# A change to a kernel

A Trainium2 kernel in Tile. Each change is traced through the code before it is run; then its result is given, and at the end why.

## The inputs

From the reference program:

~~~python
D_MODEL = 1024
BATCH = 1
SEQ = 512
DEPTH = 2
CHUNK = 64
N_MIXERS = 2
GLA_HEADS = 4
GLA_DK = D_MODEL // 2
GLA_DV = D_MODEL
GLA_DK_HEAD = GLA_DK // GLA_HEADS
GLA_DV_HEAD = GLA_DV // GLA_HEADS
GLA_GATE_RANK = 16
GLA_GATE_TAU = 16.0
GLA_IN_WIDTH = 2 * GLA_DK + 2 * GLA_DV + GLA_GATE_RANK
ATT_HEADS = 16
ATT_HEAD_DIM = D_MODEL // ATT_HEADS
LEFT_CHUNKS = 8
BAND = (LEFT_CHUNKS + 1) * CHUNK
MAX_REL = 128
N_REL = 2 * MAX_REL + 1
D_FF = 4 * D_MODEL
DEEPNORM_ALPHA = (2.0 * DEPTH) ** 0.25
DEEPNORM_BETA = (8.0 * DEPTH) ** -0.25
LN_EPS = 1e-5
RMS_EPS = 1e-6
NEG_INF = -1e30
N_GLA_LAYERS = (DEPTH + 1) // 2
N_ATT_LAYERS = DEPTH // 2
kernel_name = "hybrid_gla_chunkattn_deepnorm_adaln"
_drawn_inputs = setup_inputs
def setup_inputs(seed: int = 0) -> dict:
    key = jax.random.key(seed)
    ks = jax.random.split(key, 16)
    nrm = lambda k, shape, s: jax.random.normal(k, shape, jnp.float32) * s
    D = D_MODEL
    return {
        "x": nrm(ks[0], (BATCH, SEQ, D), 1.0),
        "c": nrm(ks[1], (BATCH, D), 1.0),
        "w_ada": nrm(ks[2], (DEPTH, D, 6 * D), 0.1 * D ** -0.5),
        "b_ada": nrm(ks[3], (DEPTH, 6 * D), 0.02),
        "ln_g": 1.0 + nrm(ks[4], (DEPTH, 2, D), 0.02),
        "ln_b": nrm(ks[5], (DEPTH, 2, D), 0.02),
        "gla_w_in": nrm(ks[6], (N_GLA_LAYERS, D, GLA_IN_WIDTH), D ** -0.5),
        "gla_w_gk2": nrm(ks[7], (N_GLA_LAYERS, GLA_GATE_RANK, GLA_DK), GLA_GATE_RANK ** -0.5),
        "gla_b_gk": nrm(ks[8], (N_GLA_LAYERS, GLA_DK), 0.1),
        "gla_g_norm": 1.0 + nrm(ks[9], (N_GLA_LAYERS, GLA_HEADS, GLA_DV_HEAD), 0.02),
        "gla_w_out": nrm(ks[10], (N_GLA_LAYERS, GLA_DV, D), DEEPNORM_BETA * GLA_DV ** -0.5),
        "att_w_in": nrm(ks[11], (N_ATT_LAYERS, D, 3 * D), D ** -0.5),
        "att_b_in": nrm(ks[12], (N_ATT_LAYERS, 3 * D), 0.02),
        "att_rel_bias": nrm(ks[13], (N_ATT_LAYERS, ATT_HEADS, N_REL), 0.2),
        "att_w_out": nrm(ks[14], (N_ATT_LAYERS, D, D), DEEPNORM_BETA * D ** -0.5),
        "ff_w1": nrm(jax.random.fold_in(ks[15], 0), (DEPTH, D, D_FF), D ** -0.5),
        "ff_w2": nrm(jax.random.fold_in(ks[15], 1), (DEPTH, D_FF, D), DEEPNORM_BETA * D_FF ** -0.5),
    }
def setup_inputs(seed=0):
    import zlib
    import numpy as np
    out = dict(_drawn_inputs(seed))
    spreads = {}
    factors = {'gla_b_gk': 6.713, 'gla_g_norm': 8.0, 'att_b_in': 7.867, 'att_rel_bias': 7.52}
    for name, (base, spread) in spreads.items():
        noise = np.random.default_rng([zlib.crc32(name.encode()), seed]).standard_normal(out[name].shape)
        drawn = base * np.exp(spread * noise) if base else spread * noise
        out[name] = __import__('jax').numpy.asarray(drawn.astype(out[name].dtype))
    for name, factor in factors.items():
        out[name] = (out[name] * factor).astype(out[name].dtype)
    return out
~~~

## The kernel

This version passes the check below. Parts that the changes do not touch are left out, as marked.

~~~python
from contextlib import ExitStack
import concourse.bass as bass
import concourse.tile as tile
import concourse.bass_isa as bass_isa
from concourse import mybir
from concourse.masks import make_identity
from concourse._compat import with_exitstack
F32 = mybir.dt.float32
F32R = mybir.dt.float32r
U32 = mybir.dt.uint32
AF = mybir.ActivationFunctionType
ALU = mybir.AluOpType
P = 128
D = 1024
S = 512
KT = D // P
HT = S // 2
ALPHA = 4.0 ** 0.25
LN_EPS = 1e-5
RMS_EPS = 1e-6
NEG = -1e30
TAU = 16.0
C_ADA = 0
C_LNG = 96
C_LNB = 128
C_BGK = 160
C_GN = 164
C_BQ = 172
C_BK = 180
N_COL = 188
SH1, SC1, G1, SH2, SC2, G2 = range(6)
class InOrder:
    def __init__(self, tc, eng):
        self.tc, self.eng, self.prev = tc, eng, None
    def __getattr__(self, name):
        f = getattr(self.eng, name)
        def g(*a, **k):
            r = f(*a, **k)
            i = getattr(r, "ins", None)
            if i is not None:
                if self.prev is not None:
                    self.tc.add_manual_dep(i, self.prev.name,
                                           mybir.DependencyInfo(mybir.DependencyClass.NoSync, mybir.DependencyReason.DATA),
                                           reason="order")
                self.prev = i
            return r
        return g
@with_exitstack
def trunk(ctx, tc, xT, c, ada, cols, gk1, gk2, w_qk, w_v, w_g, w_go, a_qk, a_v, a_bv, a_tab,
          a_win, a_o, f1, f2, out):
    nc = tc.nc
    V, A, G, T = (InOrder(tc, e) for e in (nc.vector, nc.scalar, nc.gpsimd, nc.tensor))
    const = ctx.enter_context(tc.tile_pool(name="const", bufs=1))
    xpool = ctx.enter_context(tc.tile_pool(name="xpool", bufs=1))
    act = ctx.enter_context(tc.tile_pool(name="act", bufs=26))
    rawp = ctx.enter_context(tc.tile_pool(name="rawp", bufs=5))
    wp = ctx.enter_context(tc.tile_pool(name="wp", bufs=4))
    psp = ctx.enter_context(tc.tile_pool(name="psp", bufs=8, space=bass.MemoryType.PSUM))
    out_k = out.rearrange("(k p) s -> p k s", p=P)
    uid = [0]
    def nm(s):
        uid[0] += 1
        return f"{s}{uid[0]}"
    def bank():
        return psp.tile([P, S], F32, tag="ps", name=nm("ps"))
    def act_r():
        return act.tile([P, 2, S], F32R, tag="act", name=nm("ar"))
    def act_f():
        return act.tile([P, 2, S], F32, tag="act", name=nm("af"))
    def tt(eng, o, a, b, op):
        eng.tensor_tensor(out=o, in0=a, in1=b, op=op)
    def stt(o, a, s, b, op0, op1):
        V.scalar_tensor_tensor(out=o, in0=a, scalar=s, in1=b, op0=op0, op1=op1)
    def lo_of(eng, o, x, hi):
        return eng.tensor_tensor(out=o, in0=x, in1=hi.bitcast(F32), op=ALU.subtract)
    def mm3(ps, lhs, rhs, start, stop):
        T.matmul(ps, lhs[0], rhs[0], start=start, stop=False)
        T.matmul(ps, lhs[0], rhs[1], start=False, stop=False)
        T.matmul(ps, lhs[1], rhs[0], start=False, stop=stop)
    def tab_ln():
        A.preload_act_table_set("natural_log_exp_and_others")
    col = const.tile([P, N_COL], F32, name="col")
    csil = act.tile([P, D], F32, tag="act", name="csil")
    nc.sync.dma_start(out=csil, in_=c.to_broadcast([P, D]))
    one = act.tile([P, S], F32, tag="act", name="one")
    V.memset(one, 1.0)
    warm = psp.tile([P, S], F32, tag="ps", name="warm")
    for _ in range(5):
        T.matmul(warm, one[:, 0:P], one, start=True, stop=True)
    A.activation(out=csil, in_=csil, func=AF.Silu)
    tab_ln()
    xs = [xpool.tile([P, S], F32, name=f"x{k}") for k in range(KT)]
    mods = const.tile([P, 2, 48], F32, name="mods")
    bq8 = const.tile([P, 8], F32, name="bq8")
    eps_rms = const.tile([P, 1], F32, name="eps_rms")
    ident = const.tile([P, P], F32, name="ident")
    ones_c = const.tile([P, P], F32, name="ones_c")
    ones_h = const.tile([P, P], F32, name="ones_h")
    def ada_unit(l, t, k):
        raw = rawp.tile([P, D], F32, tag="raw", name=nm("raw"))
        nc.sync.dma_start(out=raw, in_=ada[l, t * 8 + k])
        if (l, t, k) == (0, SH1, 0):
            nc.sync.dma_start(out=col, in_=cols)
            for ll in range(2):
                for ty in (SC1, G1, SC2, G2):
# ... lines 106 to 111 left out
        V.scalar_tensor_tensor(out=raw, in0=raw, scalar=1.0, in1=csil, op0=ALU.mult, op1=ALU.mult,
                               accum_out=mods[:, l, i:i + 1])
        tt(V, mods[:, l, i:i + 1], mods[:, l, i:i + 1], col[:, C_ADA + l * 48 + i:C_ADA + l * 48 + i + 1], ALU.add)
    def mod(l, t, k):
        return mods[:, l, t * 8 + k:t * 8 + k + 1]
    plan = []
    state = {"pos": 0, "look": 0}
    ready_w, ready_f = [], []
    def emit_unit():
        kind, what = plan[state["pos"]]
        state["pos"] += 1
        if kind == "a":
            ada_unit(*what)
            return
        raw = rawp.tile([P, D], F32, tag="raw", name=nm("raw"))
        if state["pos"] == 3:
            for q in range(2):
                nc.sync.dma_start(out=raw[:, q * S:(q + 1) * S], in_=what[:, q * S:(q + 1) * S])
        else:
            nc.sync.dma_start(out=raw, in_=what)
        if kind in "eEfF":
            hi = act.tile([P, D], F32R, tag="act", name=nm("fhi"))
            lo = act.tile([P, D], F32R, tag="act", name=nm("flo"))
        else:
            hi = wp.tile([P, D], F32R, tag="whi", name=nm("whi"))
            lo = wp.tile([P, D], F32R, tag="wlo", name=nm("wlo"))
        if state["pos"] == 3:
            V.tensor_copy(hi[:, 0:S], raw[:, 0:S])
            later.append(lambda: A.copy(out=hi[:, S:D], in_=raw[:, S:D]))
            later.append(lambda: lo_of(G, lo, raw, hi))
            ready_w.append((hi, lo))
            return
        if kind == "s":
            for q in range(2):
                A.copy(out=hi[:, q * S:(q + 1) * S], in_=raw[:, q * S:(q + 1) * S])
        else:
            A.copy(out=hi, in_=raw)
        lo_of(G if kind in "psEF" else V, lo, raw, hi)
        (ready_f if kind in "fF" else ready_w).append((hi, lo))
    def fill(n=None):
        n = state["look"] if n is None else n
        while len(ready_w) < n and state["pos"] < len(plan):
            emit_unit()
    def fill_f(n):
        while len(ready_f) < n:
            emit_unit()
    later = []
    def next_w(f=True):
        fill(1)
        r = ready_w.pop(0)
        if f:
            fill()
        for _ in range(2):
            if later:
                later.pop(0)()
        return r
    def add_units(units, adas=(), per=1, kind="w"):
        adas = list(adas)
        for u in units:
            plan.append((kind, u))
            for _ in range(per):
                if adas:
                    plan.append(("a", adas.pop(0)))
    def add_out(units, fgs, adas=(), early=False, pool=0):
        adas = list(adas)
        for i, u in enumerate(units):
            plan.append(("e" if early and i < 4 else "p" if i < pool else "w", u))
            if fgs and not early and 1 < i < 6:
                plan.append(("f", fgs[i - 2]))
            if adas and i < 4:
                plan.append(("a", adas.pop(0)))
        for a in adas:
            plan.append(("a", a))
        if early:
            plan.extend(("fF"[i // 2], u) for i, u in enumerate(fgs))
    def ada_list(l, *ts):
        return [(l, t, k) for t in ts for k in range(8)]
    for k in range(KT):
        plan.append(("a", (0, SH1, k)))
        plan.append(("a", (0, SC1, k)))
        plan.append(("s", w_qk[k]))
    add_units([w_v[k] for k in range(8)], ada_list(0, G1))
    add_units([w_g[k] for k in range(8)], ada_list(0, SC2, SH2), 2, kind="p")
    fg1 = lambda l: [f1[l, m] for m in range(4)]
    add_out([w_go[k] for k in range(8)], fg1(0), pool=2)
    def add_mlp(l, fgs, ad):
        ad = list(ad)
        for m in range(4, 8):
            plan.append(("p" if m < 5 else "w", f1[l, m]))
        rest = [u for g in range(3) for u in [f2[l, g * 8 + m] for m in range(8)] + [f1[l, g * 8 + 8 + m] for m in range(8)]]
        add_units(rest, ad)
        add_out([f2[l, 24 + m] for m in range(8)], fgs)
    add_mlp(0, [a_qk[0], a_qk[8], a_qk[1], a_qk[9]], ada_list(0, G2) + ada_list(1, SH1, SC1, G1, SC2, SH2))
    add_units([a_v[k] for k in range(2)], kind="p")
    add_units([a_v[k] for k in range(2, 8)])
    for p in range(2, 8):
        add_units([a_qk[p], a_qk[8 + p]])
    add_out([a_o[k] for k in range(8)], fg1(1), early=True)
    add_mlp(1, [], ada_list(1, G2))
    def wk(w, k, n=P):
        return w[0][:, k * n:(k + 1) * n], w[1][:, k * n:(k + 1) * n]
    def uk(u, k, lo=0, hi=S):
        return u[k][:, 0, lo:hi], u[k][:, 1, lo:hi]
    def mtile(u, f=True):
        w = next_w(f)
        ps = bank()
        for k in range(KT):
            mm3(ps, wk(w, k), uk(u, k), k == 0, k == KT - 1)
        return ps
    def ln_cols(l, i, nxt):
        r = {}
        g = col[:, C_LNG + (l * 2 + i) * 8:C_LNG + (l * 2 + i) * 8 + 8]
        b = col[:, C_LNB + (l * 2 + i) * 8:C_LNB + (l * 2 + i) * 8 + 8]
        r["g"], r["b"] = g, b
        if nxt is not None:
# ... lines 227 to 229 left out
            a1 = const.tile([P, 8], F32, name=nm("a1"))
            b1 = const.tile([P, 8], F32, name=nm("b1"))
            tt(G, a1, g, mS, ALU.mult)
            tt(G, b1, b, mS, ALU.mult)
            tt(G, b1, b1, mH, ALU.add)
            ag = const.tile([P, 8], F32, name=nm("ag"))
            ab = const.tile([P, 8], F32, name=nm("ab"))
# ... lines 237 to 241 left out
    def boundary(src, l, gt, open_lnt, mk_cols, fg_evac, events=None, final=False):
        acc = act_f()
        accz, accq = acc[:, 0, :], acc[:, 1, :]
        shs = act_f()
        shift = shs[:, 0, :]
        nsq = [0]
        def sq_of(x, n):
            q = shs[:, 1, 0:n]
            if n < S:
                nsq[0] += 1
                q = shs[:, 1, (nsq[0] % 2) * HT:(nsq[0] % 2 + 1) * HT]
            A.activation(out=q, in_=x, func=AF.Square)
            return q
        pss, wts, left = {}, {}, {}
        def part(m, ks):
            if m not in pss:
                wts[m] = next_w(False)
                pss[m] = bank()
                left[m] = KT
            for k in ks:
                mm3(pss[m], wk(wts[m], k), uk(src, k), left[m] == KT, left[m] == 1)
                left[m] -= 1
        def ev(m):
            stt(xs[m], pss[m], mod(l, gt, m), xs[m], ALU.mult, ALU.add)
            if m == 1:
                tt(V, accz, xs[0], xs[1], ALU.add)
        def shift_mm():
            pm = bank()
            T.matmul(pm, ones_h, accz, start=True, stop=True)
            A.copy(out=shift, in_=pm)
            for j in (4, 5, 6, 7):
                if j > 5 or "shift" in events:
                    tt(G, xs[j], xs[j], shift, ALU.subtract)
                else:
                    tt(V, xs[j], xs[j], shift, ALU.subtract)
            for j in (0, 1):
                tt(V, xs[j], xs[j], shift, ALU.subtract)
# ... lines 279 to 313 left out
        else:
            fill_f(4)
        def half_mm(m, hf, ps, j, ks=range(KT)):
            o = ps[:, j * HT:(j + 1) * HT]
            for k in ks:
                mm3(o, wk(ws[m - 4], k), uk(src, k, hf * HT, (hf + 1) * HT), k == 0, k == KT - 1)
        def half_ev(m, hf, ps, j, mid=lambda: None):
            hs = slice(hf * HT, (hf + 1) * HT)
            xh = xs[m][:, hs]
            stt(xh, ps[:, j * HT:(j + 1) * HT], mod(l, gt, m), xh, ALU.mult, ALU.add)
            q = sq_of(xh, HT)
            if final and hf and m == 7:
                return q
            tt(V, accz[:, hs], accz[:, hs], xh, ALU.add)
            mid()
            tt(V if m == 7 or (final and hf) else G, accq[:, hs], accq[:, hs], q, ALU.add)
        st = {}
        def tl(tag, bufs=2):
            return lnt.tile([P, HT], F32, tag=tag, bufs=bufs, name=nm(tag))
# ... lines 333 to 360 left out
        def stats2(hf):
            hs = slice(hf * HT, (hf + 1) * HT)
            dm, ve, y0 = st[hf]
            t = tl("d2")
            tt(V, t, y0, y0, ALU.mult)
            tt(V, xs[6][:, hs], xs[6][:, hs], dm, ALU.subtract)
            stt(t, t, -0.5, ve, ALU.mult, ALU.mult)
            y = tl("y")
            stt(y, t, 1.5, y0, ALU.add, ALU.mult)
            st[hf] = y
            for k in (1, 3, 7) if final and hf else (1, 3, 5, 7):
                tt(G, xs[k][:, hs], xs[k][:, hs], y, ALU.mult)
# ... lines 373 to 388 left out
        def ap2(hf, p):
            hs = slice(hf * HT, (hf + 1) * HT)
            for k in (2 * p, 2 * p + 1):
                lo_of(V, un[k][:, 1, hs], us[k], un[k][:, 0, hs])
        def norm(hf, k):
            hs = slice(hf * HT, (hf + 1) * HT)
            tt(V, xs[k][:, hs], xs[k][:, hs], st[hf], ALU.mult)
        pairs = {}
        def affine(hf, k, pr, dve=False):
            hs = slice(hf * HT, (hf + 1) * HT)
            g, b = lnc["g"][:, k:k + 1], lnc["b"][:, k:k + 1]
# ... lines 400 to 411 left out
        pa = {}
# ... lines 413 to 419 left out
        pb = {m: bank() for m in range(4, 8)}
# ... lines 421 to 442 left out
            def fill_in():
                norm(0, 4)
                norm(0, 6)
# ... lines 446 to 475 left out
        def fg(hf, pf, ks):
            for k in ks:
                for i in range(4):
                    mm3(pf[i // 2][:, (i % 2) * HT:(i % 2 + 1) * HT], wk(fw[i], k), uk(un, k, hf * HT, (hf + 1) * HT),
                        k == 0 and i % 2 == 0, k == KT - 1 and i % 2 == 1)
# ... lines 481 to 510 left out
    def gla():
        es = ExitStack()
        gc = es.enter_context(tc.tile_pool(name="gc", bufs=1))
        gt = es.enter_context(tc.tile_pool(name="gt", bufs=2))
        gk2_sb = gc.tile([112, S], F32, name="gk2_sb")
        gk_raw = gc.tile([P, KT, 16], F32, name="gk_raw")
        gk_sb = gc.tile([112, S], F32R, name="gk_sb")
        rmask = gc.tile([P, S], F32, name="rmask")
        sel = gc.tile([P, S], F32, name="sel")
        at = [gc.tile([P, S], F32, name=f"at{i}") for i in range(2)]
        u = [act_r() for _ in range(KT)]
        pss = [bank() for _ in range(8)]
        gk_t = wp.tile([P, D], F32R, tag="whi", name="gk_w")
# ... lines 524 to 529 left out
        for k in range(KT):
# ... lines 531 to 535 left out
            uf = gt.tile([P, S], F32, tag="t1", name=nm("uf"))
# ... lines 537 to 564 left out
        A.copy(out=gk2_r[:, 0, :], in_=gk2_sb)
# ... lines 566 to 576 left out
        A.copy(out=gk_sb[0:48, :], in_=pg[0:48, :])
# ... lines 578 to 583 left out
        def prep(h):
# ... lines 585 to 588 left out
            e = gt.tile([P, S], F32, tag="t1", name=nm("e"))
            A.activation(out=e, in_=pz, func=AF.Abs, bias=bcol)
            L = gt.tile([P, S], F32, tag="t2", name=nm("L"))
# ... lines 592 to 595 left out
            cum = gt.tile([P, 4, P], F32, tag="t3", name=nm("cum"))
            cumf = cum.rearrange("p b t -> p (b t)")
            V.tensor_tensor_scan(out=cumf, data0=rmask, data1=L, initial=0.0, op0=ALU.mult, op1=ALU.add)
            M = gt.tile([P, 4, P], F32, tag="t2", name=nm("M"))
            Mf = M.rearrange("p b t -> p (b t)")
            tt(V, M, cum, cum[:, :, 63:64].to_broadcast([P, 4, P]), ALU.subtract)
            dd = gc.tile([P, 3], F32, name=nm("dec"))
            tt(V, dd, M[:, 0:3, 127:128].rearrange("p a b -> p (a b)"),
               cum[:, 1:4, 63:64].rearrange("p a b -> p (a b)"), ALU.add)
            e1 = gt.tile([P, S], F32, tag="t1", name=nm("e1"))
            e2 = gt.tile([P, S], F32, tag="t3", name=nm("e2"))
# ... lines 607 to 617 left out
        def s1(h):
# ... lines 619 to 634 left out
            kt = gt.tile([P, 3 * P], F32, tag="kt", bufs=2, name=nm("kt"))
# ... lines 636 to 655 left out
        def s3a(h):
# ... lines 657 to 659 left out
            for d in range(2):
# ... lines 661 to 667 left out
                s = gt.tile([P, S], F32, tag="t1", name=nm("s"))
# ... lines 669 to 671 left out
            sqa = gt.tile([P, S], F32, tag="t3", name=nm("sqa"))
            tt(V, sqa, sq[0], sq[1], ALU.add)
            sqs[h] = sqa
        def s3b(h):
            ofs[h] = act_f()
            for d in range(2):
                c0 = C_GN + h * 2 + d
                stt(ofs[h][:, d, :], pos_[h][d], col[:, c0:c0 + 1], ys[h], ALU.mult, ALU.mult)
        o, ys, ofs = [], {}, {}
        def s4a(h):
            pm = bank()
            T.matmul(pm, ones_h, sqs[h], start=True, stop=True)
            y0 = gt.tile([P, S], F32, tag="y0", name=nm("y0"))
            A.activation(out=y0, in_=pm, func=AF.Ln, bias=eps_rms)
            A.activation(out=y0, in_=y0, func=AF.Exp, scale=-0.5)
            ve = gt.tile([P, S], F32, tag="t2", name=nm("ve"))
            V.tensor_scalar(out=ve, in0=pm, scalar1=RMS_EPS, scalar2=None, op0=ALU.add)
            t = gt.tile([P, S], F32, tag="t1", name=nm("t"))
# ... lines 690 to 693 left out
        def s4b(h):
            rr = [act_r(), act_r()]
            for d in range(2):
                tt(V, sgs[h][:, d, :], sgs[h][:, d, :], ofs[h][:, d, :], ALU.mult)
                A.copy(out=rr[d][:, 0, :], in_=sgs[h][:, d, :])
            for d in range(2):
                lo_of(V, rr[d][:, 1, :], sgs[h][:, d, :], rr[d][:, 0, :])
            o.extend(rr)
        gps = {}
        def gmm(m):
            if m % 2 == 0:
                sgs[m // 2] = act_f()
            gps[m] = mtile(u, m < 6)
        def silu(m):
            A.activation(out=sgs[m // 2][:, m % 2, :], in_=gps[m], func=AF.Silu)
        def vpass(n, hooks):
            pv = [bank() for _ in range(4)]
            for j in range(4):
                w = next_w()
                for kk in range(2):
                    k = 2 * j + kk
                    for i in range(4):
                        mm3(pv[i], uk(u, k, i * P, (i + 1) * P), wk(w, kk, S), k == 0, k == KT - 1)
                hooks[j]()
            for i in range(4):
                if i % 2:
                    V.tensor_copy(v[i][:, n, :], pv[i])
                else:
                    A.copy(out=v[i][:, n, :], in_=pv[i])
        nop = lambda: None
        vpass(0, [lambda: prep(0), lambda: prep(1), nop, nop])
        vpass(1, [lambda: prep(2), lambda: prep(3), lambda: s1(0), lambda: s1(1)])
        seq = {0: [lambda: silu(0), lambda: s2(0)],
               1: [lambda: silu(1), lambda: s3a(0), lambda: s2(1)],
               2: [lambda: silu(2), lambda: s1(2), lambda: s3a(1)],
               3: [lambda: silu(3), lambda: s2(2), lambda: s1(3), tab_ln, lambda: s4a(0), lambda: s4a(1), lambda: s3b(0), lambda: s3b(1)],
               4: [lambda: silu(4), lambda: s2(3), lambda: s3a(2), lambda: s4b(0)],
               5: [lambda: silu(5), lambda: s3a(3), lambda: s4b(1)],
               6: [tab_ln, lambda: s4a(2), lambda: s3b(2), lambda: s4a(3), lambda: fill(3), lambda: s4b(2), lambda: s3b(3), lambda: silu(6)],
               7: [lambda: silu(7), lambda: s4b(3)]}
        for m in range(8):
            gmm(m)
            for f in seq[m]:
                f()
        ev = [(0, range(4)), (1, range(4)), (0, (4, 5)), (1, (4, 5)), (0, (6, 7)), (1, (6, 7)), (2, range(8)), tab_ln, (3, range(4)), "shift", (3, range(4, 8))]
        return o, ev, es
    qs, ks, ql = [None] * 8, [None] * 8, [None] * 8
    def evac_qk(p, is_k, ps, h0=0, h1=S):
        hs = slice(h0, h1)
        rows = slice(0, 64), slice(64, 128)
        f = cur["tmp"].tile([P, S], F32, tag="h32", bufs=2, name=nm("f"))[:, hs]
        b, sc = (col[:, C_BK + p:C_BK + p + 1], 1.0) if is_k else (bq8[:, p:p + 1], 0.125)
        A.activation(out=f, in_=ps, func=AF.Identity, scale=sc, bias=b)
        if h0 == 0:
            (ks if is_k else qs)[p] = act_r()
            if not is_k:
                ql[p] = act_r()
                for i, r in enumerate(rows):
                    G.memset(ql[p][rows[1 - i], i, :].bitcast(F32), 0.0)
        t = (ks if is_k else qs)[p]
        def hi():
            for i, r in enumerate(rows):
                A.copy(out=t[r, i, hs], in_=f[r, :])
                if not is_k:
                    A.copy(out=t[rows[1 - i], i, hs], in_=f[r, :])
        def lo():
            for i, r in enumerate(rows):
                o = t[rows[1 - i], i, hs] if is_k else ql[p][r, i, hs]
                lo_of(V, o, f[r, :], t[r, i, hs])
        return hi, lo
    def att(u):
        es = ExitStack()
        ac = es.enter_context(tc.tile_pool(name="ac", bufs=1))
        ab_ = es.enter_context(tc.tile_pool(name="ab", bufs=2))
        cur["tmp"] = ab_
        vt = [ac.tile([P, 8, 192], F32, name=f"vt{i}") for i in range(4)]
        for i in range(4):
            G.memset(vt[i][:, :, 64:128], 1.0)
        tab_c = ac.tile([P, 16], F32, name="tab_c")
        nc.sync.dma_start(out=tab_c, in_=a_tab.to_broadcast([P, 16]))
        ng = ac.tile([P, 16], F32, name="ng")
        G.tensor_scalar(out=ng, in0=tab_c, scalar1=-1.0, scalar2=None, op0=ALU.mult)
        sab = {}
        def s_pre(h):
            sA, sB = act_f(), act_f()
            b = sB[:, 0, 256:S]
            nc.sync.dma_start(out=b, in_=a_win[h])
            sab[h] = sA, sB, b
        W = [S, 384, 256, P]
        st, mbs, sps = {}, {}, {}
        def s_mm(h):
            p = h // 2
            q, k = qs[p], ks[p]
            pss = [bank()[:, 0:S], bank()[:, 0:384]]
            pl = bank()
            pss += [pl[:, 0:256], pl[:, 256:S]]
            for j in range(4):
                ps = pss[j]
                n = max(W[j], 256)
                js = slice(j * P, (j + 1) * P)
                T.matmul(ps[:, 0:n], k[:, h % 2, js], q[:, h % 2, S - n:S], start=True, stop=False)
                T.matmul(ps[:, 0:n], k[:, h % 2, js], ql[p][:, h % 2, S - n:S], start=False, stop=True)
            sps[h] = pss
        def s_a(h):
            sA, sB, b = sab[h]
            sAf = sA.rearrange("p a b -> p (a b)")
            s = [sAf[:, 0:S], sAf[:, S:S + 384], sB[:, 0, 0:256], sAf[:, S + 384:2 * S]]
            for j in range(4):
                ps = sps[h][j]
                off = max(W[j], 256) - W[j]
                nb = min(W[j], 256)
                stt(s[j][:, 0:nb], ps[:, off:off + nb], ng[:, h:h + 1], b[:, 0:nb], ALU.add, ALU.add)
                if W[j] > 256:
                    A.copy(out=s[j][:, 256:W[j]], in_=ps[:, 256:W[j]])
            mx = sB[:, 1, :]
            V.tensor_copy(mx[:, 0:P], s[0][:, 0:P])
            tt(V, mx[:, P:S], s[0][:, P:S], s[1], ALU.max)
            tt(V, mx[:, 256:S], mx[:, 256:S], s[2], ALU.max)
            tt(V, mx[:, 384:S], mx[:, 384:S], s[3], ALU.max)
            mb = ab_.tile([P, S], F32, tag="mb", name=nm("mb"))
            G.partition_all_reduce(mb, mx, P, bass_isa.ReduceOp.max)
            st[h] = (s, sAf)
            mbs[h] = mb
        def s_b(h):
            s_b1(h)
            s_b2(h)
        def s_b1(h):
            s, sAf = st[h]
            mb = mbs[h]
            tt(V, s[0], s[0], mb, ALU.subtract)
            tt(V, s[1], s[1], mb[:, P:S], ALU.subtract)
            tt(V, s[2], s[2], mb[:, 256:S], ALU.subtract)
            tt(V, s[3], s[3], mb[:, 384:S], ALU.subtract)
        def s_b2(h):
            s, sAf = st[h]
            A.activation(out=sAf, in_=sAf, func=AF.Exp)
            A.activation(out=s[2], in_=s[2], func=AF.Exp)
        def pv(h):
            p = h // 2
            c0 = (h % 2) * 64
            ps = bank()
            s = st[h][0]
            for j in range(4):
                T.matmul(ps[:, j * P:S], vt[j][:, p, c0:c0 + P], s[j], start=(j == 0), stop=(j == 3))
            return ps
        o = []
        fin = {}
        def fin1(p, pa, pb):
            sy = act_f()
            s, y = sy[:, 0, :], sy[:, 1, :]
            A.copy(out=s[0:64, :], in_=pa[64:128, :])
            A.copy(out=s[64:128, :], in_=pb[0:64, :])
            A.activation(out=y, in_=s, func=AF.Ln)
            A.activation(out=y, in_=y, func=AF.Exp, scale=-1.0)
            fin[p] = s, y, pa, pb
        def fin2(p):
            s, y, pa, pb = fin[p]
            tt(V, s, s, y, ALU.mult)
            V.tensor_scalar(out=s, in0=s, scalar1=-1.0, scalar2=2.0, op0=ALU.mult, op1=ALU.add)
            tt(V, y, y, s, ALU.mult)
            tt(V, s[0:64, :], pa[0:64, :], y[0:64, :], ALU.mult)
            tt(V, s[64:128, :], pb[64:128, :], y[64:128, :], ALU.mult)
        def fin3(p):
            s = fin[p][0]
            r = act_r()
            A.copy(out=r[:, 0, :], in_=s)
            lo_of(V, r[:, 1, :], s, r[:, 0, :])
            o.append(r)
        bv = act_f()
        nc.sync.dma_start(out=bv.rearrange("p a b -> p (a b)"), in_=a_bv.to_broadcast([P, D]))
        def vpass(n, hooks):
            pvb = [bank() for _ in range(4)]
            for j in range(4):
                w = next_w()
                for kk in range(2):
                    k = 2 * j + kk
                    for i in range(4):
                        mm3(pvb[i], uk(u, k, i * P, (i + 1) * P), wk(w, kk, S), k == 0, k == KT - 1)
                hooks[j]()
            for i in range(4):
                ov = vt[i][:, n * 4:(n + 1) * 4, :].rearrange("p a (b c) -> p a b c", c=64)[:, :, 0:3:2, :]
                tt(V, ov, pvb[i].rearrange("p (a b c) -> p a b c", b=2, c=64),
                   bv[:, n, :].rearrange("p (a b c) -> p a b c", b=2, c=64), ALU.add)
        def both(*fs):
            def f():
                for x in fs:
                    x()
            return f
        nop = lambda: None
        s_pre(0)
        s_pre(1)
        vpass(0, [nop, nop, lambda: s_mm(0), lambda: s_a(0)])
        vpass(1, [lambda: s_mm(1), both(lambda: s_b(0), lambda: s_a(1)), nop, nop])
        prev = None
        for p in range(6):
            pq = mtile(u, False)
            s_pre(2 * p + 2)
            s_pre(2 * p + 3)
            if prev:
                fin1(*prev)
                fin2(p - 1)
            s_b1(2 * p + 1)
            s_mm(2 * p + 2)
            q_hi, q_lo = evac_qk(p + 2, 0, pq)
            if p == 5:
                q_hi()
                q_lo()
                fill(2)
            if prev:
                fin3(p - 1)
            if p < 5:
                s_a(2 * p + 2)
                s_b2(2 * p + 1)
                fill(2)
                q_hi()
                q_lo()
                pk = mtile(u, False)
                s_mm(2 * p + 3)
                k_hi, k_lo = evac_qk(p + 2, 1, pk)
                s_a(2 * p + 3)
                k_hi()
                s_b1(2 * p + 2)
                k_lo()
                fill(2)
                s_b2(2 * p + 2)
            else:
                pk = mtile(u, False)
                k_hi, k_lo = evac_qk(p + 2, 1, pk)
                s_b2(2 * p + 1)
                k_hi()
                s_a(2 * p + 2)
                k_lo()
                s_mm(2 * p + 3)
                s_a(2 * p + 3)
                fill(2)
            prev = (p, pv(2 * p), pv(2 * p + 1))
        s_pre(14)
        s_pre(15)
        hold = {}
        def e_pv(h):
            def f():
                hold[h] = pv(h)
            return f
        def t1():
            s_mm(14)
            s_b1(12)
            s_a(14)
            s_b2(12)
            fill(2)
            s_b(13)
        def t2():
            s_mm(15)
            s_a(15)
            fill(2)
            fin1(*prev)
            s_b(14)
            fin2(5)
        def t3():
            s_b1(15)
            fin1(6, hold[12], hold[13])
            fin3(5)
            s_b2(15)
            fin2(6)
            fill(3)
        def t4():
            fin3(6)
        def t5():
            fin1(7, hold[14], hold[15])
            fin2(7)
            fill(5)
            fin3(7)
        ev = [t1, (0, range(5)), t2, (1, range(3)), e_pv(12), (1, range(3, 5)), e_pv(13), t3, (2, range(3)), t4, e_pv(14), (2, (3, 4)), e_pv(15), t5,
              (0, (5,)), (1, (5,)), (2, (5,)), (3, range(6)), (0, (6,)), (1, (6,)), (2, (6,)), (3, (6,)),
              (0, (7,)), (1, (7,)), (2, (7,)), (3, (7,))]
        return o, ev, es
    def mlp_fns():
        hs = []
        def evac_h(i, ps, h0, h1):
            if i == len(hs):
                hs.append(act_r())
            h = hs[i]
            f = cur["tmp"].tile([P, S], F32, tag="h32", bufs=2, name=nm("h32"))
            r = cur["tmp"].tile([P, S], F32, tag="r32", bufs=2, name=nm("r32"))
            A.activation(out=r[:, h0:h1], in_=ps, func=AF.Relu)
            tt(V, f[:, h0:h1], r[:, h0:h1], r[:, h0:h1], ALU.mult)
            return (lambda: A.copy(out=h[:, 0, h0:h1], in_=f[:, h0:h1]),
                    lambda: lo_of(V, h[:, 1, h0:h1], f[:, h0:h1], h[:, 0, h0:h1]))
        def run(u, l):
            for g in range(4):
                for m in range(8):
                    if g or m >= 4:
                        for f in evac_h(g * 8 + m, mtile(u), 0, S):
                            f()
                cur = hs[g * 8:g * 8 + 8]
                if g < 3:
                    for m in range(8):
                        ps = mtile(cur)
                        stt(xs[m], ps, mod(l, G2, m), xs[m], ALU.mult, ALU.add)
            return hs[24:]
        return evac_h, run
    def opener(es, n):
        def f():
            if es is not None:
                es.close()
            e = ExitStack()
            cur["es"] = e
            cur["tmp"] = e.enter_context(tc.tile_pool(name=f"lnt{n}", bufs=1))
            return cur["tmp"]
        return f
    def same():
        return cur["tmp"]
    o, ev, es = gla()
    evac_h, run = mlp_fns()
    u = boundary(o, 0, G1, opener(es, 0), lambda: ln_cols(0, 0, (0, SH2, SC2)), evac_h, ev)
    hs = run(u, 0)
    u = boundary(hs, 0, G2, same, lambda: ln_cols(0, 1, (1, SH1, SC1)),
                 lambda i, ps, h0, h1: evac_qk(i // 2, i % 2, ps, h0, h1))
    cur["es"].close()
    o, ev, es = att(u)
    evac_h, run = mlp_fns()
    u = boundary(o, 1, G1, opener(es, 1), lambda: ln_cols(1, 0, (1, SH2, SC2)), evac_h, ev)
    hs = run(u, 1)
    boundary(hs, 1, G2, same, lambda: ln_cols(1, 1, None), None, final=True)
    cur["es"].close()
def kernel(**inputs):
# ... lines 1019 to 1023 left out
    def mt(w):
        k, m = w.shape
        return w.reshape(k // (8 * P), 8, P, m // P, P).transpose(0, 3, 2, 1, 4).reshape(-1, P, 8 * P)
    def half(w):
        return w.reshape(4, 2, P, 2, S).transpose(3, 0, 2, 1, 4).reshape(8, P, 2 * S)
    colsT = lambda v: v.reshape(-1, P).T
    gw = a["gla_w_in"][0]
    aw = a["att_w_in"][0]
    tab = a["att_rel_bias"][0]
    idx = np.clip(np.arange(256)[None, :] - np.arange(P)[:, None], -128, 128) + 128
    idx[64:, :64] = tab.shape[1]
    tabx = np.concatenate([tab, np.full((16, 1), NEG, np.float32)], axis=1)
    d = {
        "xT": a["x"][0].T,
        "c": a["c"],
        "ada": a["w_ada"].transpose(0, 2, 1).reshape(2, 48, P, D),
        "cols": np.concatenate([colsT(a["b_ada"]), colsT(a["ln_g"]), colsT(a["ln_b"]), colsT(a["gla_b_gk"]),
                                colsT(a["gla_g_norm"]), colsT(a["att_b_in"][0, :2 * D])], axis=1),
        "gk1": gw[:, 3072:].reshape(8, P, 16).transpose(1, 0, 2),
        "gk2": a["gla_w_gk2"][0],
        "w_qk": gw[:, :D].reshape(8, P, D),
        "w_v": half(gw[:, D:2 * D]),
        "w_g": mt(gw[:, 2 * D:3 * D]),
        "w_go": mt(a["gla_w_out"][0]),
        "a_qk": mt(aw[:, :2 * D]),
        "a_v": half(aw[:, 2 * D:]),
        "a_bv": a["att_b_in"][:, 2 * D:],
        "a_tab": tab[:, 256][None, :],
        "a_win": tabx[:, idx],
        "a_o": mt(a["att_w_out"][0]),
        "f1": np.stack([mt(w) for w in a["ff_w1"]]),
        "f2": np.stack([mt(w) for w in a["ff_w2"]]),
    }
    d = {k: cont(v) for k, v in d.items()}
    nc = bacc.Bacc("TRN2", target_bir_lowering=False, num_devices=1)
    args = [nc.dram_tensor(k, v.shape, mybir.dt.from_np(v.dtype), kind="ExternalInput").ap() for k, v in d.items()]
    args.append(nc.dram_tensor("out", (D, S), F32, kind="ExternalOutput").ap())
    with tile.TileContext(nc) as tc:
        trunk(tc, *args)
    r = run_bass_kernel_spmd(nc, [d], core_ids=[0])
    return cont(r.results[0]["out"].T)[None]
~~~

## The check

Each version is built for the chip and then run in the instruction-level simulator with its race detector on. The run must end, and the outputs must be finite and agree with the reference within bounds. A version can fail by a data race, a semaphore race, a deadlock, NaN or inf, wrong values, a read of memory that it has not written, or a refusal by the build. The simulator fills memory that was never written with NaN and refuses most reads of bytes that still belong to an earlier tile. Tile gives a tile its slot at its first write; tiles of one tag take their slots in the order in which the code first writes them, while other ready work may be reordered; a deadlock over slots is found when the kernel is built.

## Change 1, to the kernel above

~~~diff
--- before.py
+++ after.py
@@ -27,7 +27,8 @@
 C_GN = 164
 C_BQ = 172
 C_BK = 180
-N_COL = 188
+C_BV = 188
+N_COL = 196
 SH1, SC1, G1, SH2, SC2, G2 = range(6)
 class InOrder:
     def __init__(self, tc, eng):
@@ -46,7 +47,7 @@
             return r
         return g
 @with_exitstack
-def trunk(ctx, tc, xT, c, ada, cols, gk1, gk2, w_qk, w_v, w_g, w_go, a_qk, a_v, a_bv, a_tab,
+def trunk(ctx, tc, xT, c, ada, cols, gk1, gk2, w_qk, w_v, w_g, w_go, a_qk, a_v, a_tab,
           a_win, a_o, f1, f2, out):
     nc = tc.nc
     V, A, G, T = (InOrder(tc, e) for e in (nc.vector, nc.scalar, nc.gpsimd, nc.tensor))
@@ -175,7 +176,7 @@
     def add_out(units, fgs, adas=(), early=False, pool=0):
         adas = list(adas)
         for i, u in enumerate(units):
-            plan.append(("e" if early and i < 4 else "p" if i < pool else "w", u))
+            plan.append(("e" if early and 1 < i < 4 else "p" if i < pool else "w", u))
             if fgs and not early and 1 < i < 6:
                 plan.append(("f", fgs[i - 2]))
             if adas and i < 4:
@@ -202,10 +203,9 @@
         add_units(rest, ad)
         add_out([f2[l, 24 + m] for m in range(8)], fgs)
     add_mlp(0, [a_qk[0], a_qk[8], a_qk[1], a_qk[9]], ada_list(0, G2) + ada_list(1, SH1, SC1, G1, SC2, SH2))
-    add_units([a_v[k] for k in range(2)], kind="p")
-    add_units([a_v[k] for k in range(2, 8)])
-    for p in range(2, 8):
-        add_units([a_qk[p], a_qk[8 + p]])
+    DENSE = [("v", 0), ("q", 2), ("v", 1), ("q", 3), ("q", 4), ("v", 2), ("q", 5), ("q", 6), ("q", 7), ("v", 3)]
+    for what, i in DENSE:
+        add_units([a_v[2 * i], a_v[2 * i + 1]] if what == "v" else [a_qk[i], a_qk[8 + i]])
     add_out([a_o[k] for k in range(8)], fg1(1), early=True)
     add_mlp(1, [], ada_list(1, G2))
     def wk(w, k, n=P):
@@ -773,14 +773,11 @@
         nc.sync.dma_start(out=tab_c, in_=a_tab.to_broadcast([P, 16]))
         ng = ac.tile([P, 16], F32, name="ng")
         G.tensor_scalar(out=ng, in0=tab_c, scalar1=-1.0, scalar2=None, op0=ALU.mult)
-        sab = {}
         def s_pre(h):
-            sA, sB = act_f(), act_f()
-            b = sB[:, 0, 256:S]
-            nc.sync.dma_start(out=b, in_=a_win[h])
-            sab[h] = sA, sB, b
+            win[h] = act_f()
+            nc.sync.dma_start(out=win[h][:, 0, HT:S], in_=a_win[h])
         W = [S, 384, 256, P]
-        st, mbs, sps = {}, {}, {}
+        win, st, mbs, sps = {}, {}, {}, {}
         def s_mm(h):
             p = h // 2
             q, k = qs[p], ks[p]
@@ -795,9 +792,11 @@
                 T.matmul(ps[:, 0:n], k[:, h % 2, js], ql[p][:, h % 2, S - n:S], start=False, stop=True)
             sps[h] = pss
         def s_a(h):
-            sA, sB, b = sab[h]
+            sA, sB = act_f(), win[h]
+            b = sB[:, 0, HT:S]
             sAf = sA.rearrange("p a b -> p (a b)")
             s = [sAf[:, 0:S], sAf[:, S:S + 384], sB[:, 0, 0:256], sAf[:, S + 384:2 * S]]
+            mx = sB[:, 1, :]
             for j in range(4):
                 ps = sps[h][j]
                 off = max(W[j], 256) - W[j]
@@ -805,8 +804,8 @@
                 stt(s[j][:, 0:nb], ps[:, off:off + nb], ng[:, h:h + 1], b[:, 0:nb], ALU.add, ALU.add)
                 if W[j] > 256:
                     A.copy(out=s[j][:, 256:W[j]], in_=ps[:, 256:W[j]])
-            mx = sB[:, 1, :]
-            V.tensor_copy(mx[:, 0:P], s[0][:, 0:P])
+                if j == 0:
+                    A.copy(out=mx[:, 0:P], in_=s[0][:, 0:P])
             tt(V, mx[:, P:S], s[0][:, P:S], s[1], ALU.max)
             tt(V, mx[:, 256:S], mx[:, 256:S], s[2], ALU.max)
             tt(V, mx[:, 384:S], mx[:, 384:S], s[3], ALU.max)
@@ -815,17 +814,12 @@
             st[h] = (s, sAf)
             mbs[h] = mb
         def s_b(h):
-            s_b1(h)
-            s_b2(h)
-        def s_b1(h):
             s, sAf = st[h]
             mb = mbs[h]
             tt(V, s[0], s[0], mb, ALU.subtract)
             tt(V, s[1], s[1], mb[:, P:S], ALU.subtract)
+            tt(V, s[3], s[3], mb[:, 384:S], ALU.subtract)
             tt(V, s[2], s[2], mb[:, 256:S], ALU.subtract)
-            tt(V, s[3], s[3], mb[:, 384:S], ALU.subtract)
-        def s_b2(h):
-            s, sAf = st[h]
             A.activation(out=sAf, in_=sAf, func=AF.Exp)
             A.activation(out=s[2], in_=s[2], func=AF.Exp)
         def pv(h):
@@ -835,10 +829,10 @@
             s = st[h][0]
             for j in range(4):
                 T.matmul(ps[:, j * P:S], vt[j][:, p, c0:c0 + P], s[j], start=(j == 0), stop=(j == 3))
-            return ps
-        o = []
-        fin = {}
-        def fin1(p, pa, pb):
+            pvs[h] = ps
+        o, fin, pvs = [], {}, {}
+        def fin1(p):
+            pa, pb = pvs[2 * p], pvs[2 * p + 1]
             sy = act_f()
             s, y = sy[:, 0, :], sy[:, 1, :]
             A.copy(out=s[0:64, :], in_=pa[64:128, :])
@@ -849,121 +843,92 @@
         def fin2(p):
             s, y, pa, pb = fin[p]
             tt(V, s, s, y, ALU.mult)
-            V.tensor_scalar(out=s, in0=s, scalar1=-1.0, scalar2=2.0, op0=ALU.mult, op1=ALU.add)
-            tt(V, y, y, s, ALU.mult)
-            tt(V, s[0:64, :], pa[0:64, :], y[0:64, :], ALU.mult)
-            tt(V, s[64:128, :], pb[64:128, :], y[64:128, :], ALU.mult)
+            stt(y, s, 2.0, y, ALU.subtract, ALU.mult)
+            stt(s[0:64, :], pa[0:64, :], -1.0, y[0:64, :], ALU.mult, ALU.mult)
+            stt(s[64:128, :], pb[64:128, :], -1.0, y[64:128, :], ALU.mult, ALU.mult)
         def fin3(p):
             s = fin[p][0]
             r = act_r()
-            A.copy(out=r[:, 0, :], in_=s)
-            lo_of(V, r[:, 1, :], s, r[:, 0, :])
+            bv = col[:, C_BV + p:C_BV + p + 1]
+            A.activation(out=r[:, 0, :], in_=s, func=AF.Identity, bias=bv)
+            stt(r[:, 1, :], s, bv, r[:, 0, :].bitcast(F32), ALU.add, ALU.subtract)
             o.append(r)
-        bv = act_f()
-        nc.sync.dma_start(out=bv.rearrange("p a b -> p (a b)"), in_=a_bv.to_broadcast([P, D]))
-        def vpass(n, hooks):
-            pvb = [bank() for _ in range(4)]
-            for j in range(4):
-                w = next_w()
-                for kk in range(2):
-                    k = 2 * j + kk
-                    for i in range(4):
-                        mm3(pvb[i], uk(u, k, i * P, (i + 1) * P), wk(w, kk, S), k == 0, k == KT - 1)
-                hooks[j]()
-            for i in range(4):
-                ov = vt[i][:, n * 4:(n + 1) * 4, :].rearrange("p a (b c) -> p a b c", c=64)[:, :, 0:3:2, :]
-                tt(V, ov, pvb[i].rearrange("p (a b c) -> p a b c", b=2, c=64),
-                   bv[:, n, :].rearrange("p (a b c) -> p a b c", b=2, c=64), ALU.add)
-        def both(*fs):
+        vps = {}
+        def v_unit(n, j):
+            if j == 0:
+                vps[n] = [bank(), bank()]
+            w = next_w(False)
+            for kk in range(4):
+                k = 4 * j + kk
+                for i in range(4):
+                    mm3(vps[n][i // 2][:, (i % 2) * HT:(i % 2 + 1) * HT], uk(u, k, i * P, (i + 1) * P), wk(w, kk, HT),
+                        k == 0 and i % 2 == 0, k == KT - 1 and i % 2 == 1)
+            if j == 0:
+                return lambda: None
+            def evac():
+                for i in range(4):
+                    ov = vt[i][:, 2 * n:2 * n + 2, :].rearrange("p a (b c) -> p a b c", c=64)[:, :, 0:3:2, :]
+                    A.copy(out=ov, in_=vps[n][i // 2][:, (i % 2) * HT:(i % 2 + 1) * HT].rearrange(
+                        "p (a b c) -> p a b c", b=2, c=64))
+            return evac
+        def qk_unit(p, is_k):
+            ps = mtile(u, False)
+            def evac():
+                for f in evac_qk(p, is_k, ps):
+                    f()
+            return evac
+        dense = []
+        for what, i in DENSE:
+            for j in range(2):
+                dense.append((v_unit if what == "v" else qk_unit, i, j))
+        def unit():
+            f, i, j = dense.pop(0)
+            fill(1)
+            return f(i, j)
+        todo = {}
+        def slot(i, n, pvh=None, first=True):
+            s_mm(i)
+            s_a(i)
+            if i < 15:
+                s_pre(i + 1)
+            f = todo.pop("fin", None)
+            if f is not None:
+                fin1(f)
+            ev = unit() if n else None
+            fill(2)
+            if f is not None:
+                fin2(f)
+            s_b(i)
+            if f is not None:
+                fin3(f)
+            if ev:
+                ev()
+            if pvh is not None:
+                pv(pvh)
+                if pvh % 2:
+                    todo["fin"] = pvh // 2
+            for _ in range(n - 1):
+                ev = unit()
+                fill(2)
+                ev()
+        s_pre(0)
+        fill(2)
+        unit()()
+        fill(2)
+        more = {2: 2, 5: 2, 9: 3}
+        for i in range(15):
+            slot(i, more.get(i, 1), i - 1 if 0 < i < 13 else None)
+        def e(*fs):
             def f():
                 for x in fs:
                     x()
             return f
-        nop = lambda: None
-        s_pre(0)
-        s_pre(1)
-        vpass(0, [nop, nop, lambda: s_mm(0), lambda: s_a(0)])
-        vpass(1, [lambda: s_mm(1), both(lambda: s_b(0), lambda: s_a(1)), nop, nop])
-        prev = None
-        for p in range(6):
-            pq = mtile(u, False)
-            s_pre(2 * p + 2)
-            s_pre(2 * p + 3)
-            if prev:
-                fin1(*prev)
-                fin2(p - 1)
-            s_b1(2 * p + 1)
-            s_mm(2 * p + 2)
-            q_hi, q_lo = evac_qk(p + 2, 0, pq)
-            if p == 5:
-                q_hi()
-                q_lo()
-                fill(2)
-            if prev:
-                fin3(p - 1)
-            if p < 5:
-                s_a(2 * p + 2)
-                s_b2(2 * p + 1)
-                fill(2)
-                q_hi()
-                q_lo()
-                pk = mtile(u, False)
-                s_mm(2 * p + 3)
-                k_hi, k_lo = evac_qk(p + 2, 1, pk)
-                s_a(2 * p + 3)
-                k_hi()
-                s_b1(2 * p + 2)
-                k_lo()
-                fill(2)
-                s_b2(2 * p + 2)
-            else:
-                pk = mtile(u, False)
-                k_hi, k_lo = evac_qk(p + 2, 1, pk)
-                s_b2(2 * p + 1)
-                k_hi()
-                s_a(2 * p + 2)
-                k_lo()
-                s_mm(2 * p + 3)
-                s_a(2 * p + 3)
-                fill(2)
-            prev = (p, pv(2 * p), pv(2 * p + 1))
-        s_pre(14)
-        s_pre(15)
-        hold = {}
-        def e_pv(h):
-            def f():
-                hold[h] = pv(h)
-            return f
-        def t1():
-            s_mm(14)
-            s_b1(12)
-            s_a(14)
-            s_b2(12)
-            fill(2)
-            s_b(13)
-        def t2():
-            s_mm(15)
-            s_a(15)
-            fill(2)
-            fin1(*prev)
-            s_b(14)
-            fin2(5)
-        def t3():
-            s_b1(15)
-            fin1(6, hold[12], hold[13])
-            fin3(5)
-            s_b2(15)
-            fin2(6)
-            fill(3)
-        def t4():
-            fin3(6)
-        def t5():
-            fin1(7, hold[14], hold[15])
-            fin2(7)
-            fill(5)
-            fin3(7)
-        ev = [t1, (0, range(5)), t2, (1, range(3)), e_pv(12), (1, range(3, 5)), e_pv(13), t3, (2, range(3)), t4, e_pv(14), (2, (3, 4)), e_pv(15), t5,
-              (0, (5,)), (1, (5,)), (2, (5,)), (3, range(6)), (0, (6,)), (1, (6,)), (2, (6,)), (3, (6,)),
+        ev = [e(lambda: s_mm(15), lambda: s_a(15), lambda: fill(2)), (0, range(5)), lambda: pv(12), (0, (5,)),
+              e(lambda: s_b(15), lambda: fill(2)), (1, range(3)), lambda: pv(13), (1, range(3, 6)),
+              e(lambda: fin1(6), lambda: fill(3), lambda: fin2(6)), (2, range(3)), lambda: pv(14), (2, range(3, 6)), lambda: fin3(6),
+              lambda: pv(15), (3, range(6)),
+              e(lambda: fin1(7), lambda: fin2(7), lambda: fin3(7)),
+              (0, (6,)), (1, (6,)), (2, (6,)), (3, (6,)),
               (0, (7,)), (1, (7,)), (2, (7,)), (3, (7,))]
         return o, ev, es
     def mlp_fns():
@@ -1026,6 +991,8 @@
         return w.reshape(k // (8 * P), 8, P, m // P, P).transpose(0, 3, 2, 1, 4).reshape(-1, P, 8 * P)
     def half(w):
         return w.reshape(4, 2, P, 2, S).transpose(3, 0, 2, 1, 4).reshape(8, P, 2 * S)
+    def quarter(w):
+        return w.reshape(2, 4, P, 4, HT).transpose(3, 0, 2, 1, 4).reshape(8, P, 4 * HT)
     colsT = lambda v: v.reshape(-1, P).T
     gw = a["gla_w_in"][0]
     aw = a["att_w_in"][0]
@@ -1038,7 +1005,7 @@
         "c": a["c"],
         "ada": a["w_ada"].transpose(0, 2, 1).reshape(2, 48, P, D),
         "cols": np.concatenate([colsT(a["b_ada"]), colsT(a["ln_g"]), colsT(a["ln_b"]), colsT(a["gla_b_gk"]),
-                                colsT(a["gla_g_norm"]), colsT(a["att_b_in"][0, :2 * D])], axis=1),
+                                colsT(a["gla_g_norm"]), colsT(a["att_b_in"][0])], axis=1),
         "gk1": gw[:, 3072:].reshape(8, P, 16).transpose(1, 0, 2),
         "gk2": a["gla_w_gk2"][0],
         "w_qk": gw[:, :D].reshape(8, P, D),
@@ -1046,8 +1013,7 @@
         "w_g": mt(gw[:, 2 * D:3 * D]),
         "w_go": mt(a["gla_w_out"][0]),
         "a_qk": mt(aw[:, :2 * D]),
-        "a_v": half(aw[:, 2 * D:]),
-        "a_bv": a["att_b_in"][:, 2 * D:],
+        "a_v": quarter(aw[:, 2 * D:]),
         "a_tab": tab[:, 256][None, :],
         "a_win": tabx[:, idx],
         "a_o": mt(a["att_w_out"][0]),
~~~

### Trace

1. Hunks in order.
- `C_BV = 188`, `N_COL = 196`: the `col` tile grows by 8 columns, 32 bytes a partition.
- `trunk` loses `a_bv`.
- `add_out`: with `early`, units 0 and 1 become kind "w" (tags whi/wlo); units 2 and 3 stay "e" (tag act).
- `DENSE` reorders the a_v and a_qk plan units, all kind "w".
- `s_pre` makes one act tile, `win[h]`; `sA` is now made in `s_a`.
- `mx[:, 0:P]` is copied by ACT; `s_b1` and `s_b2` are merged.
- `pv` stores to `pvs`; `fin2` changes sign form; `fin3` adds the V bias.
- `vpass` becomes `v_unit` on two banks; `slot`, `unit`, `todo` and a new `ev` list drive the rest.
- Host: `quarter`, wider `cols`, no `a_bv`.

2. Arguments and columns. `d` now runs a_qk, a_v, a_tab, a_win, a_o, which is the signature's order. The columns are 96+32+32+4+8+24 = 196, and V's bias starts at 172+16 = 188. Column 188+p holds dims 128p to 128p+127: heads 2p and 2p+1 on rows 0-63 and 64-127, the layout of `fin2`'s output. Names and shapes agree.

3. Weight layout. `quarter` reshapes to (j, kk, P, n, 256) and transposes to (n, j, P, kk, 256), so unit 2n+j holds k = 4j+kk at columns kk*256. `v_unit` reads `wk(w, kk, HT)` with `k = 4 * j + kk`. Quarter n is heads 4n to 4n+3, pairs 2n and 2n+1, and the evacuation writes `vt[i][:, 2 * n:2 * n + 2, :]` at blocks 0 and 2. Both access patterns are [P,2,2,64]. Block 1 keeps the ones from the memset.

4. Could two accumulation groups in one bank clear each other? Start is `k == 0 and i % 2 == 0`. For i=0, k=0 the first matmul clears the bank's bits. For i=1 no start is given, its columns 256-511 have clear bits, and they are overwritten. The Trainium skill's PSUM page allows exactly this for disjoint columns: `first_mm` only on the first matmul issued there. No later start hits the bank before stop at k=7, i odd. The other bank of `vps[n]` does the same with i=2,3.

5. Are the units ready in time? Units consumed: one before the loop, fifteen in slots, plus 1+1+2 extra from `more`; 20 in all, as many as `dense` holds. Slot 0: v0 j1 with its evacuation; slot 1: q2 query, then `pv(0)`, whose V is ready. Slot 2: q2 key, v1 j0. Slot 3: v1 j1. Slot 4 reads pair 2, complete. Slot 5: q3 key, q4 query; `pv(4)` reads quarter 1, complete. Slot 6: q4 key. Slots 7 and 8: v2; slot 8 reads pair 4. Slot 9: `pv(8)` reads quarter 2; then q5 is finished and q6 begun. Slot 10 reads pair 5. Slots 11 and 12: q7. Slots 13 and 14: v3, before `pv(12)` in `ev`. No read comes ahead of its writer.

6. `fin`. An odd `pvh` sets `todo`; slot 2 gives pair 0, finished in slot 3, and slot 12 gives pair 5, finished in slot 13. So `o` holds 0 to 5 before `(0, range(5))` and `(0, (5,))`. `fin3(6)` and `fin3(7)` precede every k=6 and k=7 part. The part totals are eight k values for each m.

7. Arithmetic. y' = (s*y-2)*y, then pa*(-1)*y' = pa*y*(2-s*y), the former Newton step. Each `stt` has one PSUM input, and its SBUF operands share a start partition. Softmax weights sum to one after division, so a bias added after it is equal. ACT gives hi of s+bv; `stt(r[:, 1, :], s, bv, ..., ALU.add, ALU.subtract)` gives (s+bv)-hi. Writes to `r` have F32R type as before.

8. Can act's 26 slots lock? Scores hold sA(i-1), win(i-1), sA(i), win(i), win(i+1): 5. Slot 5: u 8, scores 5, o 2, sy 1, pair 3 3, pair 4 2, `csil` 1 = 22. Slot 10: 8+5+4+3+3+1 = 24. Slot 11: 8+5+5+1+3+2+1 = 25. Slot 12: 8+5+5+6+1 = 25. Slot 14: scores 12, 13 and 14 with win(15) make 7, u 8, pair 7 3, o 6, `csil` 1 = 25; `fill(2)` there takes ao1 from wp, not act. Slot 15's sA would be the 26th even with nothing freed, and u ends with v3 j1, earlier on TensorE. Every allocation fits.

9. wp has 4 slots per tag. In the slots at most two units are ready beside those in use. In `ev`, ao0, ao1 and then ao4 are held: 3. Later units reuse ao0's and ao1's slots after parts that do not need those later weights. Part of the boundary's refill is left out; the GLA boundary already runs with `w_go` units 0 to 3 in wp.

10. PSUM. Slot 3: s_mm 3, pv 2, v1 2 = 7. Slot 8: 3+1+2 = 6. `ev`: s_mm(15)'s three are freed by `s_a(15)`; parts 0 and 1 with pv 12 and 13 make 4, `fin2(6)` frees two, and the last stretch is four parts plus pv 14 and 15 = 6. At the first part, 3+1 = 4. No more than 8.

11. Unordered access? `win[h]` gets its DMA at row 0, 256:512; `s[2]` is 0:256 and `mx` is row 1. `mx[:, 0:P]` is written by ACT and 128:512 by VectorE, all before the all-reduce. Tile orders these through tile accesses. `mb` has two buffers and is used within its slot. The `pl` bank's j=3 start clears bits only, after j=2 is complete. Nothing is left unordered.

12. Space: `bv` was an act tile, so only 32 bytes are added to `col`; the full sum cannot be formed from the printed lines.

13. Weighing: no fault was met. The riskiest new access is `pv(12)`'s read of V quarter 3, closed by slot 14's `ev()`; next is act occupancy, 25 of 26. The residual risk is in the boundary lines left out. The forecast is a pass.

Verdict before the run: it passes the check (chance of passing: 83 in 100).

### Result

The version passed the check. It also gave the right result on a Trainium2 chip.

## Why change 1 passed

A near version was refused by the build:

~~~text
ValueError: Not enough space for pool "ab" with 11 kb per partition, max_allocated=0 in MemoryType.SB. There was 8.625 kb per partition left
  Pool allocated at kernel.py:767
  line 1028, in kernel: trunk(tc, *args)
~~~

From that version to this one:

~~~diff
--- before.py
+++ after.py
@@ -775,7 +775,6 @@
         G.tensor_scalar(out=ng, in0=tab_c, scalar1=-1.0, scalar2=None, op0=ALU.mult)
         def s_pre(h):
-            b = ab_.tile([P, HT], F32, tag="b", bufs=3, name=nm("b"))
-            nc.sync.dma_start(out=b, in_=a_win[h])
-            win[h] = b
+            win[h] = act_f()
+            nc.sync.dma_start(out=win[h][:, 0, HT:S], in_=a_win[h])
         W = [S, 384, 256, P]
         win, st, mbs, sps = {}, {}, {}, {}
@@ -794,5 +793,6 @@
             sps[h] = pss
         def s_a(h):
-            sA, sB, b = act_f(), act_f(), win[h]
+            sA, sB = act_f(), win[h]
+            b = sB[:, 0, HT:S]
             sAf = sA.rearrange("p a b -> p (a b)")
             s = [sAf[:, 0:S], sAf[:, S:S + 384], sB[:, 0, 0:256], sAf[:, S + 384:2 * S]]
~~~

The easiest place to break was SBUF space, and `win[h] = act_f()` keeps it right. The near version added `ab_.tile([P, HT], F32, tag="b", bufs=3, ...)`. Its pool "ab" then held "h32" at 2 x 2 KiB, "mb" at 2 x 2 KiB and "b" at 3 x 1 KiB: 11 KiB, the figure in the message, against 8.625 left. Without tag "b" the pool needs 8 KiB, so 0.625 KiB remains.

The bias window now lies in `win[h][:, 0, HT:S]`, the unused half-row of the tile that `s_a` takes as `sB`. The rule comes from the message: a pool's tags times their buffers must fit what is left.

The price is one "act" slot held early for head i+1. It fits: slot 14 holds `u` 8, scores of heads 12 to 14 six, `win[15]` one, pair 7 three, `o` six and `csil` one, which is 25 of 26. Within the tile, the window (256:512 of row 0), `s[2]` (0:256 of row 0) and `mx` (row 1) do not overlap.

The trace in hindsight. The forecast was right. Steps 8 and 11 decided it: the act count, recounted as 24 in slot 10 and 25 in slots 11, 12 and 14, and the disjoint parts of `win[h]`. One sentence of step 7 is false as written: only the two `stt` calls on `pa` and `pb` have a PSUM input, while the one that writes `y` and the one in `fin3` have none. This changes nothing, since no `stt` has more than one. Step 12 left the real margin open: it looked at `bv` and `col` but not at pool "ab", whose two tags add up to 8 KiB; the 8.625 left was known only from the message. Step 9 rested partly on left-out boundary lines. The result settles for this build that the weight slots and the total space fit; the chip run gave the right result too.

To carry over. When a prefetched window gets a new home, add up tags times buffers for the pool it would join, and count the slots of the pool it borrows from, including the buffer now held one trip earlier.
